# A change to a kernel

A Trainium2 kernel in raw Bass. Each change is traced through the code before it is run; then its result is given, and at the end why.

## The inputs

From the reference program:

~~~python
D_MODEL = 1024
BATCH = 1
SEQ = 1024
DEPTH = 1
CHUNK = 64
POOL_WIDTH = D_MODEL // 2
POOL_WINDOWS = (2, 4, 8, 16)
N_POOL_GROUPS = len(POOL_WINDOWS)
POOL_GROUP = POOL_WIDTH // N_POOL_GROUPS
ATTN_WIDTH = D_MODEL - POOL_WIDTH
HEAD_DIM = 64
N_HEADS = ATTN_WIDTH // HEAD_DIM
Q_BLOCK = 128
IN_WIDTH = POOL_WIDTH + 3 * ATTN_WIDTH + N_HEADS
N_EXPERTS = 32
TOP_K = 4
D_EXPERT = D_MODEL
SWIGLU_LIMIT = 7.0
SWIGLU_ALPHA = 1.702
EXPERT_BLOCK = 128
RMS_EPS = 1e-5
kernel_name = 'hybrid_pool_fox_moe_block'
_drawn_inputs = setup_inputs
def setup_inputs(seed: int = 0) -> dict:
    key = jax.random.key(seed)
    ks = jax.random.split(key, 16)
    f32 = jnp.float32
    L = DEPTH
    def nrm(k, shape, scale):
        return jax.random.normal(k, shape, f32) * scale
    return {
        'x': nrm(ks[0], (BATCH, SEQ, D_MODEL), 1.0),
        'g_mix': 1.0 + nrm(ks[1], (L, D_MODEL), 0.05),
        'w_in': nrm(ks[2], (L, D_MODEL, IN_WIDTH), D_MODEL ** -0.5),
        'b_forget': 2.0 + nrm(ks[3], (L, N_HEADS), 0.5),
        'w_pool': nrm(ks[4], (L, N_POOL_GROUPS, POOL_GROUP, POOL_GROUP), POOL_GROUP ** -0.5),
        'pool_scale': 1.0 + nrm(ks[5], (L, POOL_WIDTH), 0.1),
        'w_out': nrm(ks[6], (L, D_MODEL, D_MODEL), D_MODEL ** -0.5),
        'g_ffn': 1.0 + nrm(ks[7], (L, D_MODEL), 0.05),
        'w_router': nrm(ks[8], (L, D_MODEL, N_EXPERTS), D_MODEL ** -0.5),
        'b_router': nrm(ks[9], (L, N_EXPERTS), 0.01),
        'w_up': nrm(ks[10], (L, N_EXPERTS, D_MODEL, 2 * D_EXPERT), D_MODEL ** -0.5),
        'b_up': nrm(ks[11], (L, N_EXPERTS, 2 * D_EXPERT), 0.01),
        'w_down': nrm(ks[12], (L, N_EXPERTS, D_EXPERT, D_MODEL), D_EXPERT ** -0.5),
        'b_down': nrm(ks[13], (L, N_EXPERTS, D_MODEL), 0.01),
        'g_final': 1.0 + nrm(ks[14], (D_MODEL,), 0.05),
    }
def setup_inputs(seed=0):
    import zlib
    import numpy as np
    out = dict(_drawn_inputs(seed))
    spreads = {}
    factors = {'b_up': 8.0, 'b_down': 8.0}
    for name, (base, spread) in spreads.items():
        noise = np.random.default_rng([zlib.crc32(name.encode()), seed]).standard_normal(out[name].shape)
        drawn = base * np.exp(spread * noise) if base else spread * noise
        out[name] = __import__('jax').numpy.asarray(drawn.astype(out[name].dtype))
    for name, factor in factors.items():
        out[name] = (out[name] * factor).astype(out[name].dtype)
    return out
~~~

## The kernel

This version passes the check below. Parts that the changes do not touch are left out, as marked.

~~~python
from contextlib import ExitStack, nullcontext
import numpy as np
import concourse.bass as bass
from concourse import mybir
F32 = mybir.dt.float32
F32R = mybir.dt.float32r
BF16 = mybir.dt.bfloat16
I32 = mybir.dt.int32
U32 = mybir.dt.uint32
ALU = mybir.AluOpType
ACT = mybir.ActivationFunctionType
AX = mybir.AxisListType
P = 128
D = 1024
S = 1024
KT = D // P
# ... lines 17 to 23 left out
NE = 32
TOPK = 4
EPS = 1e-5
LIMIT = 7.0
ALPHA = 1.702
NEG = -1.0e30
CW = 512
NCH = 6
SLOTS = 160
MAX_ITEMS = 57 + 4
ITEMS = 64
WIDTHS = (128, 136, 152, SLOTS)
# ... lines 36 to 42 left out
    def take(self, name, shape, dt, at=None):
        size = 1
        for n in shape[1:]:
            size *= n
        size *= 2 if dt == BF16 else 4
        off = self.at if at is None else at
        if at is None:
            self.at += (size + 31) // 32 * 32
            assert self.at <= self.end, (name, self.at, self.end)
        return self.nc.alloc_sbuf_tensor_at(name, shape, dt, offset=off)
def build(nc, x, g_mix, w_in, b_forget, w_pool, pool_scale, w_out, g_ffn, w_router, b_router,
          w_up, b_up, w_down, b_down, g_final, ident_in, out):
    ctx = ExitStack()
    with ctx:
        def sem(name):
            return ctx.enter_context(nc.semaphore(name))
# ... lines 59 to 68 left out
        raw = [keep.take(f"weights{i}", [P, KT, CW], F32) for i in range(NCH)]
        raw_r = [keep.take(f"weights{i}_r", [P, KT, CW], F32R, at=raw_at + 4 * KT * CW * i) for i in range(NCH)]
# ... lines 71 to 73 left out
        ident = keep.take("ident", [P, P], F32)
        identb = keep.take("identb", [P, P], BF16)
        one = keep.take("one", [P, 1], F32)
# ... lines 77 to 82 left out
        psum = [ps[:, i * 512:(i + 1) * 512] for i in range(8)]
        psum2 = [ps[:, i * 1024:(i + 1) * 1024] for i in range(4)]
        s_raw = [sem(f"chunk_landed{i}") for i in range(NCH)]
        s_pd = sem("item_chunk_used")
# ... lines 87 to 182 left out
        def quarter(t, q):
            return t[:, 2 * q:2 * q + 2, :]
# ... lines 185 to 196 left out
        with nc.Block() as block:
# ... lines 198 to 291 left out
            def evac(eng, n):
                eng.wait_ge(s_g, n + 1)
                if N_U <= n < N_Q:
                    g, half = divmod(n - N_U, 2)
                    if g >= 2:
                        eng.wait_ge(s_uv, POOL_DONE[g - 2])
                    dst = ubuf[g % 2][:, PAD + half * 512:PAD + half * 512 + 512]
                else:
                    if n >= 4:
                        eng.wait_ge(s_st[n % 4], stored_before(n))
                    dst = stage[n % 4][:]
                if n % 2 == 0:
                    eng.activation(dst, psum[n % 4][:], ACT.Copy).then_inc(s_ge[0], 1)
                else:
                    eng.tensor_copy(dst, psum[n % 4][:]).then_inc(s_ge[1], 1)
# ... lines 307 to 317 left out
            def _(act):
# ... lines 319 to 322 left out
                def squares(i):
# ... lines 324 to 328 left out
                    act.activation(rst[:, i:i + 1], ssq[:, i:i + 1], ACT.Sqrt, bias=epsb[:],
                                   scale=1.0 / D).then_inc(s_sq, 1)
# ... lines 331 to 359 left out
                def pool_out(g):
                    for half in range(2):
# ... lines 362 to 364 left out
                        act.activation(pout[g % 2][:, half * 512:half * 512 + 512], psum[6 + half][:], ACT.Copy,
                                       scale=psc[:, g:g + 1]).then_inc(s_pe, 1)
# ... lines 367 to 385 left out
            def _(dve):
# ... lines 387 to 417 left out
                for half in range(2):
                    dve.wait_ge(s_fa, half + 1)
                    dve.scalar_tensor_tensor(out=fz[:, half * 512:half * 512 + 512], in0=psum[6 + half][0:NH, :], scalar=bfc[:],
                                             in1=fln[:, half * 512:half * 512 + 512], op0=ALU.add, op1=ALU.add).then_inc(s_fv, 1)
                dve.wait_ge(s_fv, 2)
                dve.scalar_tensor_tensor(out=fabs[:], in0=fz[:], scalar=-1.0, in1=fz[:],
                                         op0=ALU.mult, op1=ALU.max).then_inc(s_fv, 1)
                def forget_cumulate():
                    dve.wait_ge(s_fa, 4)
                    dve.scalar_tensor_tensor(out=fabs[:], in0=fz[:], scalar=0.0, in1=fln[:],
                                             op0=ALU.min, op1=ALU.subtract).then_inc(s_fv, 1)
                    dve.wait_ge(s_fv, 4)
                    dve.tensor_scalar(fln[:], fabs[:], -1.0, None, ALU.mult).then_inc(s_fx, 1)
                    dve.wait_ge(s_fx, 1)
                    dve.tensor_tensor_scan(negc[:], fln[:], fln[:], 0.0, ALU.add, ALU.max).then_inc(s_fv, 1)
                dve.wait_ge(s_rc, PAD)
                cnt = 4
                for g in range(NG):
# ... lines 436 to 442 left out
                    for lev in range(g + 1):
# ... lines 444 to 448 left out
                        dve.tensor_tensor(dst[:, PAD:], src[:, PAD:], src[:, PAD - w:PAD + S - w],
                                          ALU.add).then_inc(s_uv, 1)
# ... lines 451 to 454 left out
                    dve.scalar_tensor_tensor(out=other[:, PAD:], in0=src[:, PAD:], scalar=1.0 / w,
                                             in1=u[:, PAD:], op0=ALU.mult, op1=ALU.subtract).then_inc(s_uv, 1)
                    cnt += 1
                    dve.wait_ge(s_uv, cnt)
                    dve.tensor_tensor(src[:, PAD:PAD + w - 1], src[:, PAD:PAD + w - 1], rc[:, 0:w - 1], ALU.mult).then_inc(s_uv, 1)
                    cnt += 1
                    dve.wait_ge(s_uv, cnt)
                    dve.tensor_tensor(other[:, PAD:PAD + w - 1], src[:, PAD:PAD + w - 1],
                                      u[:, PAD:PAD + w - 1], ALU.subtract).then_inc(s_uv, 1)
# ... lines 464 to 468 left out
                for n in range(N_Q, GRP):
# ... lines 470 to 475 left out
                    if n == N_Q + 8:
                        dve.wait_ge(s_nh, 1)
                        dve.tensor_tensor(ncl[:], negc[:], nch[:].bitcast(F32), ALU.subtract).then_inc(s_nl, 1)
# ... lines 479 to 635 left out
        with nc.Block() as block:
            @block.sync
            def _(sp):
# ... lines 639 to 641 left out
                sp.dma_start(gfr[:], g_ffn.to_broadcast([P, D])).then_inc(s_mc, 16)
                for half in range(2):
                    sp.dma_start(raw[4 + half][:], pro_chunks[4 + half]).then_inc(s_wo[half], 16)
# ... lines 645 to 654 left out
            def evac_pt(eng, j, n, parity):
                for tb, k0, blocks in banks(n):
# ... lines 657 to 662 left out
                    if parity == 0:
                        eng.activation(dst, src, ACT.Copy).then_inc(s_E[0], 1)
# ... lines 665 to 667 left out
            def _(act):
                act.sem_inc(s_P[0], P_AHEAD[0])
                act.sem_inc(s_P[1], P_AHEAD[1])
                act.sem_inc(s_E[0], 1)
# ... lines 672 to 677 left out
                def round_y(j, part):
                    act.wait_ge(s_yT[part], j + 1)
                    act.activation(four_tiles(ya_hi, j, part), psum[5 + part][:].rearrange("p (a b t) -> p a b t", a=2, b=2),
                                   ACT.Copy).then_inc(s_yh[part], 1)
                exp(0, 0)
                exp(0, 1)
                with act.Fori(0, NH // 2) as j:
                    for n in range(QT):
# ... lines 686 to 692 left out
                        if n == 5:
                            act.wait_ge(s_mc, 32)
                            act.activation(yp_hi[:, bass.ds(j, 1), :], ypool[:, bass.ds(j, 1), :], ACT.Copy).then_inc(s_oh, 1)
                        if n in (9, 13):
# ... lines 697 to 699 left out
                            act.activation(raw_r[half][:, q, :], raw[4 + half][:, q, :], ACT.Copy).then_inc(s_oh, 1)
                round_y(NH // 2 - 1, INNER)
            @block.vector
            def _(dve):
                dve.sem_inc(s_E[1], 1)
                dve.sem_inc(s_yl[OUTER], 1)
                dve.sem_inc(s_yl[INNER], 1)
                dve.sem_inc(s_Oy, 1)
# ... lines 708 to 715 left out
                def y_rows(j, n):
# ... lines 717 to 719 left out
                    dve.tensor_scalar(ytok[:, qi, h2 * HD:(h2 + 1) * HD], psum[7][:, 0:HD], rrs[:, n:n + 1], None,
                                      ALU.mult).then_inc(s_Oy, 1)
                def rest_y(j, part):
                    dve.wait_ge(s_yh[part], j + 1)
                    dve.tensor_tensor(four_tiles(ya_lo, j, part), psum[5 + part][:].rearrange("p (a b t) -> p a b t", a=2, b=2),
                                      four_tiles(ya_hi, j, part).bitcast(F32), ALU.subtract).then_inc(s_yl[part], 1)
                for n in (0, 1, 2):
                    neg_max(0, n)
                with dve.Fori(0, NH // 2) as j:
                    for n in range(QT):
# ... lines 730 to 743 left out
                        if n == 7:
                            dve.wait_ge(s_oh, 3 * j + 1)
                            dve.tensor_tensor(yp_lo[:, bass.ds(j, 1), :], ypool[:, bass.ds(j, 1), :],
                                              yp_hi[:, bass.ds(j, 1), :].bitcast(F32), ALU.subtract).then_inc(s_ol, 1)
                        if n in (11, 15):
# ... lines 749 to 751 left out
                            dve.tensor_tensor(raw_r[4 + half][:, q, :], raw[4 + half][:, q, :],
                                              raw_r[half][:, q, :].bitcast(F32), ALU.subtract).then_inc(s_ol, 1)
# ... lines 754 to 757 left out
            def _(pe):
                pe.sem_inc(s_T, 6)
                pe.sem_inc(s_O, 4)
# ... lines 761 to 839 left out
        s_dl = sem("disp_landed")
        BIGI = 4096
        DISP_CONSTS = 8 + NFULL + len(WIDTHS)
        xr = [m.take(f"x_res{i}", [P, D], F32) for i in range(2)]
        x2 = [m.take(f"x2_{i}", [P, D], F32) for i in range(4)]
        h2r = [m.take(f"h2_row{i}", [P, D], F32) for i in range(4)]
# ... lines 846 to 854 left out
        sqd = m.take("x2_square_dump", [P, D], BF16)
        rst2 = m.take("x2_rstd", [P, NT], F32)
        gsum = m.take("gate_sum", [P, NT, 2], F32)
        ohe = m.take("one_hot", [P, TOPK, NE], F32)
# ... lines 859 to 864 stand in the diff
        s_x2 = sem("x2_done")
        s_xs = sem("x2_squares")
# ... lines 867 to 877 left out
        s_b0 = sem("b_down_zeroed")
        s_bh = sem("b_down_rounded")
# ... lines 880 to 888 left out
        tbf = m.take("item_base", [P, ITEMS], F32)
        nit = m.take("class_last", [NE, NCLS + 2], I32)
# ... lines 891 to 896 stand in the diff
        gq = m.take("count_over", [NE, NFULL], F32)
        hx = m.take("class_below", [NE, NCLS + 1], F32)
# ... lines 899 to 905 left out
        part = m.take("last_part", [NE, ITEMS], F32)
# ... lines 907 to 913 left out
        xg = m.take("xg", [P, KT, SLOTS], F32)
        gl = m.take("glu", [P, 4, SLOTS], F32)
        sg = m.take("glu_sigmoid", [P, 4, SLOTS], F32)
        ln_ = m.take("lin", [P, 4, SLOTS], F32)
        tm = m.take("glu_lin", [P, 4, SLOTS], F32)
# ... lines 919 to 921 left out
        whi = [m.take(f"w_down_rounded{i}", [P, KT, CW], F32R) for i in range(2)]
        ac = [m.take(f"acc{i}", [P, D], F32, at=raw_at + 4 * D * i) for i in range(NT)]
        uh_at = m.at
        uh = m.take("hidden_r", [P, KT, P], F32R)
# ... lines 926 to 929 left out
        dump = m.take("final_dump", [P, D], BF16, at=rows_at)
        sel = m.take("select", [P, NT, 2 * P], BF16)
        pcol = m.take("position_col", [P, NT], F32)
        selx = m.take("expert_select", [P, P], F32R)
# ... lines 934 to 940 left out
        m.at = yp_at + 4 * 4 * S
        ul_at = m.at
# ... lines 943 to 948 stand in the diff
        s_pc = sem("position_col_done")
        s_sel = sem("select_done")
# ... lines 951 to 954 left out
        s_xt = sem("x_transposed")
        s_xe = [sem("xg_even_done"), sem("xg_odd_done")]
        s_gn = sem("gate_next_done")
        s_cur = sem("index_gate_now")
# ... lines 959 to 964 stand in the diff
        s_wb = sem("w_down_rest_done")
        s_rd = sem("rest_products")
        s_uh = sem("hidden_r_done")
        s_ul = sem("hidden_rest_done")
# ... lines 969 to 971 left out
        s_bs = sem("expert_select_done")
# ... lines 973 to 978 left out
        s_fo = sem("final_rows")
        s_fs = sem("final_stored")
# ... lines 981 to 986 stand in the diff
            def last_item(eng):
                return eng.value_load(nit[0:1, NCLS:NCLS + 1], min_val=NCLS - 1, max_val=MAX_ITEMS)
            def by_width(eng, ends, item):
                last_narrow = eng.value_load(nit[0:1, NCLS + 1:], min_val=1, max_val=MAX_ITEMS)
                first = 0
                for w, last, blocks in zip((P, *WIDTHS), (last_narrow, *ends), (1, 2, 2, 2, 2)):
                    with eng.Fori(first, last) as i:
                        item(i, w, blocks)
                    first = last
            def before_last(eng, i, w, n_items):
                return eng.If(i + 1 < n_items) if w == WIDTHS[-1] else nullcontext()
            def x_evac(eng, i, parity, blocks=2):
                for r in range(parity, 4, 2):
                    eng.wait_ge(s_xt, 4 * i + r + 1)
                    for b in range(blocks):
                        dst = xg[:, 2 * r:2 * r + 2, b * P:b * P + BLK[b]]
                        src = psum[4 + r][:, 2 * b * P:2 * (b + 1) * P].rearrange("p (k t) -> p k t", k=2)[:, :, 0:BLK[b]]
                        if parity == 0:
                            last = eng.activation(dst, src, ACT.Copy)
                        else:
                            last = eng.tensor_copy(dst, src)
                    last.then_inc(s_xe[parity], 1)
            @block.sync
            def _(sp):
                for i in range(NT):
# ... lines 1012 to 1014 left out
                    if i == 1:
                        sp.dma_start(wr[:], w_router[0].rearrange("(k p) e -> p k e", p=P)).then_inc(s_mc, 16)
                        sp.dma_start(brr[:], b_router.to_broadcast([P, NE])).then_inc(s_mc, 16)
# ... lines 1018 to 1023 stand in the diff
                e0 = sp.value_load(tab[0:1, 0:1], min_val=0, max_val=NE - 1)
                for c in range(NCH):
                    if c == 1:
                        n_items = sp.value_load(nit[0:1, NCLS - 1:NCLS], min_val=NE, max_val=MAX_ITEMS)
                    sp.dma_start(raw[c][:], item_chunk(e0, c)).then_inc(s_raw[c], 16)
                with sp.Fori(0, n_items - 1) as i:
                    e = sp.value_load(tab[0:1, bass.ds(i + 1, 1)], min_val=0, max_val=NE - 1)
                    for c in range(NCH):
                        sp.wait_ge(s_pd, i * NCH + (c + 1))
                        sp.dma_start(raw[c][:], item_chunk(e, c)).then_inc(s_raw[c], 16)
                sp.wait_ge(s_sd, n_items)
                sp.dma_start(gfin[:], g_final.unsqueeze(0).to_broadcast([P, D])).then_inc(s_gf, 16)
                last = last_item(sp)
                for i in range(NT):
                    if i % 4 == 0:
                        sp.wait_ge(s_pd, last * NCH + (1 + i // 4))
# ... lines 1040 to 1044 left out
            def _(pool):
                pool.iota(ioe[:], pattern=[[1, NE]], base=0, channel_multiplier=0,
# ... lines 1047 to 1053 stand in the diff
                pool.affine_select(out=tri[:], in_=onb[:], pattern=[[1, P]], compare_op=ALU.is_gt, fill=0.0,
                                   base=0, channel_multiplier=-1).then_inc(s_dc, 1)
# ... lines 1056 to 1063 left out
                for q, w in enumerate(WIDTHS[:-1]):
# ... lines 1065 to 1071 left out
                for i in range(NT):
# ... lines 1073 to 1079 left out
                    pool.dma_start(h2g_d[i * P:(i + 1) * P, 0:D], h2r[i % 4][:]).then_inc(s_hs[i % 4], 16)
# ... lines 1081 to 1093 left out
                pool.sem_inc(s_sd, 1)
# ... lines 1095 to 1102 left out
                with pool.Fori(0, n_items - 1) as i:
# ... lines 1104 to 1107 left out
                    for b in range(2):
                        pool.indirect_dma_start(out=acc_d, out_offset=bass.IndirectOffsetOnAxis(ap=ixc[0:BLK[b], b:b + 1], axis=0),
                                                in_=yr[b][0:BLK[b], :], in_offset=None, bounds_check=last_row,
                                                oob_is_err=False, compute_op=ALU.add).then_inc(s_sc, 16)
                    pool.wait_ge(s_sc, i * 32 + 32)
                    pool.sem_inc(s_sd, 1)
                pool.wait_ge(s_cur, n_items + 1)
                pool.wait_ge(s_pd, last * NCH + 3)
# ... lines 1116 to 1128 left out
            def _(act):
                def root(i):
# ... lines 1131 to 1135 left out
                    act.activation(tiny[:, 4:5], tiny[:, 3:4], ACT.Sqrt, bias=epsb[:], scale=1.0 / D).then_inc(s_xs, 1)
                def h2_t(i, b):
# ... lines 1138 to 1140 left out
                    act.activation(h2t[i % 2][:, 4 * b:4 * b + 4, :], psum[4 + b][:].rearrange("p (k t) -> p k t", k=4),
                                   ACT.Copy).then_inc(s_te, 1)
                def h2_rows(i):
                    act.wait_ge(s_xi, i + 1)
                    act.activation(h2r[i % 4][:], h2r[i % 4][:], ACT.Copy, scale=rst2[:, i:i + 1]).then_inc(s_h2, 1)
# ... lines 1146 to 1158 left out
                for i in range(NT):
                    last = act.activation(gall[:, i, :], ex[:, i, :], ACT.Copy, accum_out=gsum[:, i, 0:1])
                last.then_inc(s_ex, 1)
                act.wait_ge(s_gv, 2)
# ... lines 1163 to 1188 stand in the diff
                    act.wait_ge(s_rd, 2 * item + 2)
                    for j in range(4):
                        q = slice(32 * j, 32 * j + 32)
                        last = act.activation(yr[1][0:32, 256 * j:256 * j + 256], psum[1][q, 0:256], ACT.Copy, scale=gc[q, 1:2])
                    return last
                def y_evac(i, w):
# ... lines 1195 to 1198 left out
                    for c in (4, 5):
                        act.wait_ge(s_pd, i * NCH + (c + 1))
                        for q in range(2):
                            last = act.activation(yr[0][:, (c - 4) * 512 + q * 256:(c - 4) * 512 + q * 256 + 256],
                                                  psum[2 * (c % 2)][:, q * 256:q * 256 + 256], ACT.Copy, scale=gc[:, 0:1])
                            if q == 0:
# ... lines 1205 to 1211 stand in the diff
                def row_scale(source, j):
                    if j >= 1:
# ... lines 1214 to 1217 left out
                    act.activation(fs[:, NT + 2 + j:NT + 3 + j], fs[:, j:j + 1], ACT.Sqrt, bias=epsb[:],
                                   scale=1.0 / D).then_inc(s_fa2, 1)
# ... lines 1220 to 1233 left out
            def _(dve):
# ... lines 1235 to 1239 left out
                def residual(i, half):
# ... lines 1241 to 1245 left out
                    dve.tensor_tensor(x2[i % 4][:, c], psum[2 * (i % 2) + half][:], xr[i % 2][:, c], ALU.add).then_inc(s_x2, 1)
                def scaled(i, half):
# ... lines 1248 to 1251 left out
                    dve.tensor_tensor(h2r[i % 4][:, c], x2[i % 4][:, c], gfr[:, c], ALU.mult).then_inc(s_hg, 1)
# ... lines 1253 to 1255 left out
                def choose(i):
# ... lines 1257 to 1259 left out
                    dve.scalar_tensor_tensor(out=lg[:, i, :], in0=psum[6 + i % 2][:, 0:NE], scalar=rst2[:, i:i + 1], in1=brr[:],
                                             op0=ALU.mult, op1=ALU.add).then_inc(s_rv, 1)
# ... lines 1262 to 1271 left out
                    with nc.allow_low_precision(reason="a sum of four values that are 0 or 1, one at most 1"):
                        dve.tensor_reduce(msk[:, i, :], ohe[:].rearrange("p j e -> p e j"), AX.X, ALU.add).then_inc(s_rv, 1)
# ... lines 1274 to 1291 left out
                dve.tensor_tensor(ex[:], lg[:], top8[:, :, 0:1].to_broadcast([P, NT, NE]), ALU.subtract).then_inc(s_gl, 1)
# ... lines 1293 to 1306 left out
                dve.tensor_tensor(ex[:], ex[:], msk[:], ALU.mult).then_inc(s_gv, 1)
# ... lines 1308 to 1332 left out
                dve.tensor_scalar(nit[:, NCLS + 1:], cb[:, 0:1], -1.0, None, ALU.add)
# ... lines 1334 to 1338 left out
                done(dve.scalar_tensor_tensor(out=pm, in0=psum[0][:, 0:NT * NE], scalar=1.0, in1=mk,
                                              op0=ALU.add, op1=ALU.mult))
                dve.tensor_scalar(pm, pm, -1.0, None, ALU.add)
                dve.wait_ge(s_dp, 5)
                done(dve.tensor_copy(tab[:], psum[4][:, 0:ITEMS]))
                done(dve.tensor_scalar(tbf[:], psum[4][:, ITEMS:2 * ITEMS], NOBODY, None, ALU.add))
                dve.sem_inc(s_tb, 1)
                def bias_tables():
                    dve.wait_ge(s_dp, 4)
# ... lines 1348 to 1354 stand in the diff
                dve.sem_inc(s_hf, 1)
                dve.memset(gn[:], 0.0).then_inc(s_gn, 1)
                def position_col(i, blocks):
                    slots = P if blocks == 1 else SLOTS
                    e = dve.value_load(tab[0:1, bass.ds(i, 1)], min_val=0, max_val=NE - 1)
                    dve.wait_ge(s_ip, i + 1)
                    dve.tensor_scalar(pcol[:].unsqueeze(2), posm[:, :, bass.ds(e, 1)], tbf[:, bass.ds(i, 1)], None,
                                      ALU.subtract).then_inc(s_pc, 1)
# ... lines 1363 to 1366 left out
                def index(i, blocks):
                    token = psum[4][:, 0:2 * blocks].rearrange("p (b a) -> p b a", a=2)
                    dve.wait_ge(s_ip, i + 2)
                    dve.tensor_scalar(ixs[:, 0:blocks], token[:, :, 0], float(BIGI), None, ALU.add).then_inc(s_is, 1)
                    dve.wait_ge(s_is, i + 1)
                    dve.tensor_tensor(ixn[:, 0:blocks], ixs[:, 0:blocks], token[:, :, 1], ALU.add).then_inc(s_ix, 1)
                def x_in(i, blocks):
# ... lines 1374 to 1377 left out
                    dve.tensor_copy(gn[:, 0:1], rows[0][:, bass.ds(e + D, 1)]).then_inc(s_gn, 2 // blocks)
                    if blocks == 2:
                        for j in range(4):
                            last = dve.tensor_copy(gn[32 * j:32 * j + 32, 1:2], rows[1][0:32, bass.ds(e + D, 1)])
                        last.then_inc(s_gn, 1)
# ... lines 1383 to 1395 stand in the diff
                    if c in GLU:
                        dve.wait_ge(s_hf, 2 * i + part + 1)
                        for t in range(4):
                            last = dve.tensor_scalar(gl[:, t, 0:w], psum[2 * (c % 2) + t // 2][:, (t % 2) * w:(t % 2 + 1) * w],
                                                     bup[:, 4 * part + t, bass.ds(e, 1)], LIMIT, ALU.add, ALU.min)
                        last.then_inc(s_evd, 1)
                        return
                    for t in range(4):
                        last = dve.tensor_scalar(ln_[:, t, 0:w], psum[2 * (c % 2) + t // 2][:, (t % 2) * w:(t % 2 + 1) * w],
                                                 bup[:, KT + 4 * part + t, bass.ds(e, 1)], LIMIT + 1.0, ALU.add, ALU.min)
                    last.then_inc(s_evd, 1)
                    dve.wait_ge(s_evd, 4 * i + c + 1)
                    dve.scalar_tensor_tensor(out=tm[:, :, 0:w], in0=ln_[:, :, 0:w], scalar=1.0 - LIMIT, in1=gl[:, :, 0:w],
                                             op0=ALU.max, op1=ALU.mult).then_inc(s_tm, 1)
                    dve.wait_ge(s_tm, 2 * i + part + 1)
                    dve.wait_ge(s_sg, 2 * i + part + 1)
                    dve.tensor_tensor(hid[:, 4 * part:4 * part + 4, 0:w], tm[:, :, 0:w], sg[:, :, 0:w],
                                      ALU.mult).then_inc(s_hf, 1)
# ... lines 1414 to 1422 left out
                dve.tensor_copy(gn[:, 0:1], rows[0][:, bass.ds(e + D, 1)]).then_inc(s_gn, 1)
                x_evac(dve, 0, 1, 1)
                dve.wait_ge(s_rw[1], 16)
                dve.wait_ge(s_zy, 2)
                def item(i, w, blocks):
# ... lines 1428 to 1433 stand in the diff
                    dve.wait_ge(s_ye, 4 * i + 1)
                    dve.wait_ge(s_eva, 2 * i + 2)
                    dve.wait_ge(s_gn, 2 * i + 2)
# ... lines 1437 to 1462 stand in the diff
                    dve.wait_ge(s_fa2, 2 * j + 2)
                    dve.reciprocal(fs[:, 2 * NT + 4 + j:2 * NT + 5 + j], fs[:, NT + 2 + j:NT + 3 + j]).then_inc(s_fr, 1)
                    dve.wait_ge(s_fr, j + 1)
                    dve.scalar_tensor_tensor(out=dst, in0=src, scalar=fs[:, 2 * NT + 4 + j:2 * NT + 5 + j],
                                             in1=gfin[:], op0=ALU.mult, op1=ALU.mult).then_inc(s_fo, 1)
# ... lines 1468 to 1474 left out
                dve.tensor_tensor(yr[1][0:BLK[1], :], yr[1][0:BLK[1], :], arow[1][0:BLK[1], :], ALU.add).then_inc(s_fy, 1)
                for half in range(2):
                    dve.wait_ge(s_pd, last * NCH + (half + 5))
                    h = slice(half * 512, half * 512 + 512)
                    dve.scalar_tensor_tensor(out=yr[0][:, h], in0=psum[2 * half][:], scalar=gc[:, 0:1], in1=arow[0][:, h],
                                             op0=ALU.mult, op1=ALU.add).then_inc(s_fy, 1)
# ... lines 1481 to 1483 left out
            def _(pe):
                pe.wait_ge(s_mc, 32)
                def out_proj(i, half, between):
# ... lines 1487 to 1492 left out
                    for k in range(KT):
                        hi = yp_hi[:, k, tok] if k < 4 else ya_hi[:, k - 4, tok]
                        lo = yp_lo[:, k, tok] if k < 4 else ya_lo[:, k - 4, tok]
# ... lines 1496 to 1547 left out
                    last = pe.matmul(o, tri[:], msk[:, i, :], start=(i == 0), stop=True)
                last.then_inc(s_dp, 1)
# ... lines 1550 to 1556 stand in the diff
                pe.wait_ge(s_dv, N_ROW)
                pe.matmul(psum[4][:, 0:2 * ITEMS], onf[0:NE, :], row2[:].rearrange("e a i -> e (a i)"), start=True,
                          stop=True).then_inc(s_dp, 1)
                def index_product(i, blocks):
                    pe.wait_ge(s_sel, i + 1)
                    for b in range(blocks):
# ... lines 1563 to 1566 left out
                def x_rows_ready(i):
                    for b in range(2):
                        pe.wait_ge(s_rw[b], 16 * i + 16)
                    pe.wait_ge(s_ix, i + 1)
                def x_transpose(k, blocks=2):
                    for b in range(blocks):
                        c = (2 * b + k % 2) * P
                        last = pe.transpose(psum[4 + k // 2][:, c:c + P], rows[b][:, k * P:(k + 1) * P], ident[:])
                    if k % 2 == 1:
                        last.then_inc(s_xt, 1)
                def group(i, w, c):
                    if c == 0:
                        pe.wait_ge(s_eva, 2 * i + 1)
                        pe.wait_ge(s_xe[0], 2 * i + 2)
                        pe.wait_ge(s_xe[1], 2 * i + 2)
                    elif c == 1:
                        pe.wait_ge(s_eva, 2 * i + 2)
                    else:
                        pe.wait_ge(s_evd, 4 * i + c - 1)
                    pe.wait_ge(s_raw[c], 16 * i + 16)
                    for t in range(4):
                        o = psum[2 * (c % 2) + t // 2][:, (t % 2) * w:(t % 2 + 1) * w]
                        for k in range(KT):
# ... lines 1590 to 1595 stand in the diff
                        for j in range(4):
                            c, n = 4 + j // 2, 256 * (j % 2)
                            last = pe.matmul(psum[1][32 * j:32 * j + 32, 0:256], hid[:, k, P:], raw[c][:, k, n:n + 256],
                                             start=(k == 0), stop=False)
                    if part == 1:
                        for j in range(4):
# ... lines 1602 to 1636 stand in the diff
                pe.wait_ge(s_tb, 1)
                ends = class_ends(pe)
# ... lines 1639 to 1641 left out
                for k in range(KT):
                    x_transpose(k, 1)
                pe.wait_ge(s_bt, 1)
                def item(i, w, blocks):
                    group(i, w, 0)
                    group(i, w, 1)
# ... lines 1648 to 1653 stand in the diff
                        x_rows_ready(i + 1)
                    else:
                        with pe.If(i + 1 < n_items):
# ... lines 1657 to 1663 stand in the diff
def kernel(**inputs):
    import concourse.bacc as bacc
# ... lines 1666 to 1672 left out
    args.append(nc.dram_tensor("out_0", (1, S, D), F32, kind="ExternalOutput").ap())
# ... lines 1674 to 1676 left out
~~~

## The check

Each version is built for the chip and then run in the instruction-level simulator with its race detector on. The run must end, and the outputs must be finite and agree with the reference within bounds. A version can fail by a data race, a semaphore race, a deadlock, NaN or inf, wrong values, a read of memory that it has not written, or a refusal by the build. The simulator fills memory that was never written with NaN and refuses most reads of bytes that still belong to an earlier tile. The race detector takes semaphore waits and drains, with what follows from them, as order. Queue order serves between TensorE's matmuls and transposes, except in the row-tile case below; on another engine it does not order a compute instruction's write after an earlier compute instruction's read, whatever the distance. It also counts as data races, when nothing orders them, two engines on one PSUM bank and 32-partition quadrant, reads included; two matmuls from different row tiles of one tiling mode into one bank and quadrant; and two Pool instructions in which different Q7 cores both read or both write the same 16 partitions, the cores being counted from each operand's start partition. A wait on an engine's compute instruction covers its earlier compute instructions. Most reads of SBUF or PSUM bytes last written under another tensor's name are refused, padding included.

## Change 1, to the kernel above

~~~diff
--- before.py
+++ after.py
@@ -859,6 +859,7 @@
         gall = m.take("gates_dense", [P, NT, NE], F32)
         bdn = m2.take("b_down_sb", [P, D], F32)
         ioe = m.take("iota_e", [P, NE], F32)
+        bu2 = m.take("b_up_second_part", [P, D], F32)
         s_io = sem("iota_e_set")
         s_xr = [sem(f"x_res_landed{i}") for i in range(2)]
         s_og = sem("out_proj_done")
@@ -891,6 +892,7 @@
         bup = m.take("b_up_t", [P, 2 * KT, NE], F32)
         bdn_at = m.at
         bdn_r = m.take("b_down_split", [P, D], F32R)
+        bur = m.take("b_up_split", [P, D], F32R)
         pme = m.take("expert_rows", [P, NE], F32)
         moe_at = m.at
         sm = m.take("small", [NE, 8], F32)
@@ -943,6 +945,8 @@
         ul = m.take("hidden_rest", [P, KT, P], F32R)
         arow = [m.take(f"acc_rows{b}", [P, D], F32, at=raw_at + 4 * (KT * CW * 2 + D * b)) for b in range(2)]
         yr = [m.take(f"y_rows{b}", [P, D], F32) for b in range(2)]
+        xl = m.take("xg_rest", [P, KT, P], F32R)
+        xh = m.take("xg_rounded", [P, KT, P], F32R)
         BLK = (P, SLOTS - P)
         s_z = sem("rows_select_zeroed")
         s_zy = sem("y_zeroed")
@@ -959,6 +963,9 @@
         s_evd = sem("up_evacuated")
         s_eva = sem("down_evacuated")
         s_sg = sem("sigmoid_done")
+        s_xh = sem("xg_rounded_done")
+        s_xl = sem("xg_rest_done")
+        s_ht = sem("hidden_transposed")
         s_tm = sem("glu_lin_done")
         s_hf = sem("hidden_done")
         s_wa = sem("w_down_rounded")
@@ -981,6 +988,9 @@
         s_po = sem("last_rows_stored")
         s_gf = sem("g_final_landed")
         GLU = (0, 2)
+        def as_rows(t):
+            return t[:].rearrange("p a s -> p (a s)")[:, 0:CW]
+        gl_rows, sg_rows, ln_rows, tm_rows = as_rows(gl), as_rows(sg), as_rows(ln_), as_rows(tm)
         with nc.Block() as block:
             def class_ends(eng):
                 return [eng.value_load(nit[0:1, c:c + 1], min_val=c + 2, max_val=MAX_ITEMS) for c in range(NCLS)]
@@ -1018,6 +1028,8 @@
                         sp.dma_start(bul[:], b_up[0]).then_inc(s_dl, 16)
                         for r in range(2):
                             sp.dma_start(bdn[r * NE:(r + 1) * NE, :], b_down[0]).then_inc(s_dl, 16)
+                            sp.dma_start(bu2[r * NE:(r + 1) * NE, 0:CW], b_up[0, :, CW:D]).then_inc(s_dl, 16)
+                            sp.dma_start(bu2[r * NE:(r + 1) * NE, CW:], b_up[0, :, D + CW:]).then_inc(s_dl, 16)
                 sp.wait_ge(s_ex, 3)
                 sp.dma_start(h2g_d.rearrange("(i p) r -> p i r", p=P)[:, :, D:ROW], gall[:]).then_inc(s_gs, 16)
                 sp.wait_ge(s_tb, 1)
@@ -1047,7 +1059,8 @@
                           allow_small_or_imprecise_dtypes=True).then_inc(s_io, 1)
                 pool.wait_ge(s_io, 1)
                 pool.memset(bdn[2 * NE:, :], 0.0).then_inc(s_b0, 1)
-                pool.wait_ge(s_b0, 1)
+                pool.memset(bu2[2 * NE:, :], 0.0).then_inc(s_b0, 1)
+                pool.wait_ge(s_b0, 2)
                 pool.memset(onf[:], 1.0).then_inc(s_dc, 1)
                 pool.memset(onb[:], 1.0).then_inc(s_dc, 1)
                 pool.wait_ge(s_dc, 2)
@@ -1163,26 +1176,47 @@
                 for i in range(NT):
                     last = act.activation(gall[:, i, :], ex[:, i, :], ACT.Copy, scale=gsum[:, i, 1:2])
                 last.then_inc(s_ex, 1)
-                act.wait_ge(s_b0, 1)
-                act.wait_ge(s_dl, 48)
+                act.wait_ge(s_b0, 2)
+                act.wait_ge(s_dl, 112)
                 act.wait_ge(s_og, 2 * NT)
                 act.activation(bdn_r[:], bdn[:], ACT.Copy).then_inc(s_bh, 1)
+                act.activation(bur[:, 0:CW], bu2[:, 0:CW], ACT.Copy).then_inc(s_bh, 1)
+                act.activation(bur[:, CW:], bu2[:, CW:], ACT.Identity, bias=one[:]).then_inc(s_bh, 1)
                 act.sem_inc(s_eva, 2)
                 act.sem_inc(s_ye, 1)
                 act.wait_ge(s_tb, 1)
                 ends = class_ends(act)
                 n_items = ends[-1]
-                def round_weights(i, c):
+                def round_weights(i, c, quarters=range(4)):
                     act.wait_ge(s_raw[c], 16 * i + 16)
-                    for q in range(4):
-                        act.activation(quarter(whi[c - 4], q), quarter(raw[c], q), ACT.Copy).then_inc(s_wa, 1)
+                    for q in quarters:
+                        act.activation(quarter(whi[c % 2], q), quarter(raw[c], q), ACT.Copy).then_inc(s_wa, 1)
                 def round_hidden(i, part):
                     act.wait_ge(s_hf, 2 * i + part + 2)
                     act.activation(uh[:, 4 * part:4 * part + 4, :], hid[:, 4 * part:4 * part + 4, 0:P], ACT.Copy).then_inc(s_uh, 1)
-                def sigmoids(i, w):
-                    for part, c in enumerate(GLU):
-                        act.wait_ge(s_evd, 4 * i + c + 1)
-                        act.activation(sg[:, :, 0:w], gl[:, :, 0:w], ACT.Sigmoid, scale=ALPHA).then_inc(s_sg, 1)
+                def sigmoid(i, part, w):
+                    act.wait_ge(s_evd, 4 * i + GLU[part] + 1)
+                    act.activation(sg[:, :, 0:w], gl[:, :, 0:w], ACT.Sigmoid, scale=ALPHA).then_inc(s_sg, 1)
+                def narrow_item(i):
+                    act.wait_ge(s_xe[1], 2 * i + 2)
+                    act.activation(xh[:], xg[:, :, 0:P], ACT.Copy).then_inc(s_xh, 1)
+                    round_weights(i, 2)
+                    sigmoid(i, 0, P)
+                    round_weights(i, 3)
+                    round_hidden(i, 0)
+                    act.wait_ge(s_evd, 4 * i + 3)
+                    act.activation(sg_rows, gl_rows, ACT.Sigmoid, scale=ALPHA).then_inc(s_sg, 1)
+                    act.wait_ge(s_pd, NCH * i + 3)
+                    round_weights(i, 4)
+                    act.wait_ge(s_pd, NCH * i + 4)
+                    round_weights(i, 5, range(2))
+                    act.wait_ge(s_ht, i + 1)
+                    act.activation(uh[:, 4:, :], psum[1][:].rearrange("p (k t) -> p k t", k=4), ACT.Copy).then_inc(s_uh, 1)
+                    round_weights(i, 5, range(2, 4))
+                def wide_item(i, w):
+                    act.sem_inc(s_wa, 8)
+                    for part in range(2):
+                        sigmoid(i, part, w)
                         round_weights(i, 4 + part)
                         round_hidden(i, part)
                 def y_rest(item):
@@ -1205,7 +1239,10 @@
                                 last.then_inc(s_ye, 2)
                         last.then_inc(s_eva, 1)
                 def item(i, w, blocks):
-                    sigmoids(i, w)
+                    if w == P:
+                        narrow_item(i)
+                    else:
+                        wide_item(i, w)
                     with before_last(act, i, w, n_items):
                         x_evac(act, i + 1, 0, blocks)
                         y_evac(i, w)
@@ -1348,7 +1385,10 @@
                     dve.tensor_copy(bup[:, 0:KT, :], psum[2][:, 0:KT * NE].rearrange("p (t e) -> p t e", t=KT))
                     dve.tensor_scalar(bup[:, KT:, :], psum[2][:, KT * NE:].rearrange("p (t e) -> p t e", t=KT), 1.0, None, ALU.add)
                     dve.tensor_tensor(pme[:], ident[:, 0:NE], ident[:, NE:2 * NE], ALU.add)
-                    dve.wait_ge(s_bh, 1)
+                    dve.wait_ge(s_bh, 3)
+                    dve.tensor_tensor(bur[NE:2 * NE, 0:CW], bu2[NE:2 * NE, 0:CW], bur[NE:2 * NE, 0:CW].bitcast(F32), ALU.subtract)
+                    dve.scalar_tensor_tensor(out=bur[NE:2 * NE, CW:], in0=bu2[NE:2 * NE, CW:], scalar=1.0,
+                                             in1=bur[NE:2 * NE, CW:].bitcast(F32), op0=ALU.add, op1=ALU.subtract)
                     done(dve.tensor_tensor(bdn_r[NE:2 * NE, :], bdn[NE:2 * NE, :], bdn_r[NE:2 * NE, :].bitcast(F32), ALU.subtract))
                     dve.sem_inc(s_bt, 1)
                 dve.sem_inc(s_cur, 1)
@@ -1383,13 +1423,31 @@
                     x_evac(dve, i, 1, blocks)
                 def weight_rest(i, c, quarters):
                     for q in quarters:
-                        dve.wait_ge(s_wa, 8 * i + 4 * (c - 4) + q + 1)
-                        dve.tensor_tensor(quarter(raw_r[c], q), quarter(raw[c], q), quarter(whi[c - 4], q).bitcast(F32),
+                        dve.wait_ge(s_wa, 16 * i + 4 * (c - 2) + q + 1)
+                        dve.tensor_tensor(quarter(raw_r[c], q), quarter(raw[c], q), quarter(whi[c % 2], q).bitcast(F32),
                                           ALU.subtract).then_inc(s_wb, 1)
                 def hidden_rest(i, part):
                     dve.wait_ge(s_uh, 2 * i + part + 1)
                     h = slice(4 * part, 4 * part + 4)
                     dve.tensor_tensor(ul[:, h, :], hid[:, h, 0:P], uh[:, h, :].bitcast(F32), ALU.subtract).then_inc(s_ul, 1)
+                def second_part_rows(i):
+                    dve.wait_ge(s_pd, i * NCH + 3)
+                    dve.wait_ge(s_hf, 2 * i + 2)
+                    dve.tensor_scalar(gl_rows, psum[0][:], LIMIT, None, ALU.min).then_inc(s_evd, 1)
+                    weight_rest(i, 4, range(4))
+                    dve.wait_ge(s_pd, i * NCH + 4)
+                    dve.tensor_scalar(ln_rows, psum[2][:], LIMIT + 1.0, None, ALU.min).then_inc(s_evd, 1)
+                    dve.wait_ge(s_evd, 4 * i + 4)
+                    dve.scalar_tensor_tensor(out=tm_rows, in0=ln_rows, scalar=1.0 - LIMIT, in1=gl_rows,
+                                             op0=ALU.max, op1=ALU.mult).then_inc(s_tm, 1)
+                    dve.wait_ge(s_tm, 2 * i + 2)
+                    dve.wait_ge(s_sg, 2 * i + 2)
+                    dve.tensor_tensor(ln_rows, tm_rows, sg_rows, ALU.mult).then_inc(s_hf, 1)
+                    weight_rest(i, 5, range(2))
+                    dve.wait_ge(s_uh, 2 * i + 2)
+                    dve.tensor_tensor(ul[:, 4:, :], psum[1][:].rearrange("p (k t) -> p k t", k=4), uh[:, 4:, :].bitcast(F32),
+                                      ALU.subtract).then_inc(s_ul, 1)
+                    weight_rest(i, 5, range(2, 4))
                 def evac(i, w, c, e):
                     dve.wait_ge(s_pd, i * NCH + (c + 1))
                     part = c // 2
@@ -1428,6 +1486,12 @@
                     e = dve.value_load(tab[0:1, bass.ds(i, 1)], min_val=0, max_val=NE - 1)
                     with before_last(dve, i, w, n_items):
                         position_col(i + 1, blocks)
+                    if w == P:
+                        dve.wait_ge(s_xh, i + 1)
+                        dve.tensor_tensor(xl[:], xg[:, :, 0:P], xh[:].bitcast(F32), ALU.subtract).then_inc(s_xl, 1)
+                        weight_rest(i, 2, range(3))
+                    else:
+                        dve.sem_inc(s_wb, 8)
                     evac(i, w, 0, e)
                     dve.tensor_copy(selx[:], pme[:, bass.ds(e, 1)].to_broadcast([P, P])).then_inc(s_bs, 1)
                     dve.wait_ge(s_sd, i + 1)
@@ -1437,26 +1501,24 @@
                     dve.wait_ge(s_ix, i + 1)
                     dve.tensor_copy(ixc[:], ixn[:])
                     dve.tensor_copy(gc[:], gn[:]).then_inc(s_cur, 1)
+                    if w == P:
+                        weight_rest(i, 2, range(3, 4))
+                        weight_rest(i, 3, range(4))
                     with before_last(dve, i, w, n_items):
                         index(i + 1, blocks)
-                    for c in range(1, 4):
-                        evac(i, w, c, e)
-                        if c == 1:
-                            if w == P:
-                                weight_rest(i, 4, range(4))
-                            hidden_rest(i, 0)
-                        elif c == 2:
-                            if w == P:
-                                weight_rest(i, 5, range(4))
-                        elif w == P:
-                            hidden_rest(i, 1)
-                        else:
-                            for part in range(2):
-                                dve.wait_ge(s_rd, 2 * i + part + 1)
-                                for down in (4, 5):
-                                    weight_rest(i, down, range(2 * part, 2 * part + 2))
-                                if part == 0:
-                                    hidden_rest(i, 1)
+                    evac(i, w, 1, e)
+                    hidden_rest(i, 0)
+                    if w == P:
+                        second_part_rows(i)
+                    else:
+                        evac(i, w, 2, e)
+                        evac(i, w, 3, e)
+                        for part in range(2):
+                            dve.wait_ge(s_rd, 2 * i + part + 1)
+                            for down in (4, 5):
+                                weight_rest(i, down, range(2 * part, 2 * part + 2))
+                            if part == 0:
+                                hidden_rest(i, 1)
                     with before_last(dve, i, w, n_items):
                         x_in(i + 1, blocks)
                 def scaled_rows(dst, src, j):
@@ -1550,7 +1612,7 @@
                 pe.wait_ge(s_dv, N_CLS)
                 pe.matmul(psum[3][0:NE, 0:NCLS], trif[0:NE, 0:NE], cc[:], start=True, stop=True)
                 pe.matmul(psum[3][0:NE, NCLS:2 * NCLS], onf[0:NE, 0:NE], cc[:], start=True, stop=True).then_inc(s_dp, 1)
-                pe.wait_ge(s_dl, 48)
+                pe.wait_ge(s_dl, 112)
                 for t in range(2 * KT):
                     last = pe.transpose(psum[2][:, t * NE:(t + 1) * NE], bul[:, t * P:(t + 1) * P], ident[0:NE, 0:NE])
                 last.then_inc(s_dp, 1)
@@ -1590,6 +1652,43 @@
                             last = pe.matmul(o, raw[c][:, k, t * P:(t + 1) * P], xg[:, k, 0:w],
                                              start=(k == 0), stop=(k == KT - 1))
                     last.then_inc(s_pd, 1)
+                def row_group(i, c):
+                    o, lo = psum[2 * (c % 2)][:], raw_r[c]
+                    pe.wait_ge(s_evd, 4 * i + c - 1)
+                    if c == 2:
+                        pe.wait_ge(s_xl, i + 1)
+                        pe.wait_ge(s_bs, i + 1)
+                    for k in range(KT):
+                        if k % 2 == 0:
+                            pe.wait_ge(s_wb, 16 * i + 4 * (c - 2) + k // 2 + 1)
+                        pe.matmul(o, xh[:, k, :], whi[c % 2][:, k, :], start=(k == 0), stop=False)
+                        pe.matmul(o, xh[:, k, :], lo[:, k, :], start=False, stop=False)
+                        pe.matmul(o, xl[:, k, :], whi[c % 2][:, k, :], start=False, stop=False)
+                    pe.matmul(o, selx[:], bur[:, (c - 2) * CW:(c - 1) * CW], start=False, stop=True).then_inc(s_pd, 1)
+                def narrow_down(i, blocks):
+                    for part in range(2):
+                        for c in (4, 5):
+                            o, lo = psum[2 * (c % 2)][:], raw_r[c]
+                            if part == 0:
+                                pe.wait_ge(s_evd, 4 * i + c - 1)
+                            if c == 4:
+                                pe.wait_ge(s_ul, 2 * i + part + 1)
+                            for k in range(4 * part, 4 * part + 4):
+                                if part == 0:
+                                    x_transpose(k + 4 * (c - 4), blocks)
+                                if k % 2 == 0:
+                                    pe.wait_ge(s_wb, 16 * i + 4 * (c - 2) + k // 2 + 1)
+                                pe.matmul(o, uh[:, k, :], whi[c % 2][:, k, :], start=(k == 0), stop=False)
+                                pe.matmul(o, uh[:, k, :], lo[:, k, :], start=False, stop=False)
+                                pe.matmul(o, ul[:, k, :], whi[c % 2][:, k, :], start=False, stop=False)
+                            if part == 0 and c == 4:
+                                pe.wait_ge(s_hf, 2 * i + 3)
+                                for j in range(4):
+                                    last = pe.transpose(psum[1][:, j * P:(j + 1) * P], ln_rows[:, j * P:(j + 1) * P], ident[:])
+                                last.then_inc(s_ht, 1)
+                            if part == 1:
+                                pe.matmul(o, selx[:], bdn_r[:, (c - 4) * CW:(c - 3) * CW], start=False, stop=True).then_inc(s_pd, 1)
+                    pe.sem_inc(s_rd, 2)
                 def rest_product(i, part):
                     pe.wait_ge(s_hf, 2 * i + part + 2)
                     for k in range(4 * part, 4 * part + 4):
@@ -1602,35 +1701,32 @@
                             last = pe.matmul(psum[1][32 * j:32 * j + 32, 0:256], selx[:, 0:32].bitcast(F32),
                                              bdn_r[:, 256 * j:256 * j + 256].bitcast(F32), start=False, stop=True)
                     last.then_inc(s_rd, 1)
-                def split_down(i, w, blocks, x_next):
+                def wide_down(i, blocks, x_next):
                     for c in (4, 5):
                         pe.wait_ge(s_raw[c], 16 * i + 16)
                     pe.wait_ge(s_bs, i + 1)
                     for part in range(2):
-                        if w > P:
-                            if part == 0:
-                                pe.wait_ge(s_evd, 4 * i + 3)
-                            rest_product(i, part)
+                        if part == 0:
+                            pe.wait_ge(s_evd, 4 * i + 3)
+                        rest_product(i, part)
                         pe.wait_ge(s_ul, 2 * i + part + 1)
                         for c in (4, 5):
                             if part == 0:
                                 pe.wait_ge(s_evd, 4 * i + c - 1)
                             for k in range(4 * part, 4 * part + 4):
                                 if k % 2 == 0:
-                                    pe.wait_ge(s_wa, 8 * i + 4 * (c - 4) + k // 2 + 1)
+                                    pe.wait_ge(s_wa, 16 * i + 4 * (c - 2) + k // 2 + 1)
                                 if part == 0 and x_next:
                                     x_transpose(k + 4 * (c - 4), blocks)
-                                pe.matmul(psum[2 * (c % 2)][:], uh[:, k, :], whi[c - 4][:, k, :], start=(k == 0), stop=False)
-                                pe.matmul(psum[2 * (c % 2)][:], ul[:, k, :], whi[c - 4][:, k, :], start=False, stop=False)
-                    for c, part in ((4, 0), (5, 0), (4, 1), (5, 1)) if w > P else ((4, 0), (4, 1), (5, 0), (5, 1)):
+                                pe.matmul(psum[2 * (c % 2)][:], uh[:, k, :], whi[c % 2][:, k, :], start=(k == 0), stop=False)
+                                pe.matmul(psum[2 * (c % 2)][:], ul[:, k, :], whi[c % 2][:, k, :], start=False, stop=False)
+                    for c, part in ((4, 0), (5, 0), (4, 1), (5, 1)):
                         o = psum[2 * (c % 2)][:]
-                        pe.wait_ge(s_wb, 8 * i + (4 * part + 2 * (c - 3) if w > P else 4 * (c - 3)))
+                        pe.wait_ge(s_wb, 16 * i + 8 + 4 * part + 2 * (c - 3))
                         for k in range(4 * part, 4 * part + 4):
                             pe.matmul(o, uh[:, k, :], raw_r[c][:, k, :], start=False, stop=False)
                         if part == 1:
                             pe.matmul(o, selx[:], bdn_r[:, (c - 4) * CW:(c - 3) * CW], start=False, stop=True).then_inc(s_pd, 1)
-                    if w == P:
-                        pe.sem_inc(s_rd, 2)
                 pe.sem_inc(s_ip, 1)
                 pe.wait_ge(s_z, 3)
                 index_product(0, 1)
@@ -1648,6 +1744,12 @@
                     with before_last(pe, i, w, n_items):
                         pe.wait_ge(s_ye, 4 * i + 1)
                         index_product(i + 1, blocks)
+                    if w == P:
+                        row_group(i, 2)
+                        row_group(i, 3)
+                        x_rows_ready(i + 1)
+                        narrow_down(i, blocks)
+                        return
                     group(i, w, 2)
                     group(i, w, 3)
                     if w < WIDTHS[-1]:
@@ -1657,7 +1759,7 @@
                             x_rows_ready(i + 1)
                             for k in range(KT):
                                 x_transpose(k)
-                    split_down(i, w, blocks, w < WIDTHS[-1])
+                    wide_down(i, blocks, w < WIDTHS[-1])
                 by_width(pe, ends, item)
 _INS = ["x", "g_mix", "w_in", "b_forget", "w_pool", "pool_scale", "w_out", "g_ffn", "w_router", "b_router",
         "w_up", "b_up", "w_down", "b_down", "g_final"]
~~~

### Trace

1. Hunks in order.
- `bu2` [P,1024] F32 and `bur` F32R are new; `xl` and `xh` [P,8,128] F32R are new; semaphores `s_xh`, `s_xl`, `s_ht` are new.
- `as_rows` gives [P,512] views of `gl`, `sg`, `ln_`, `tm`.
- SP issues four more DMAs on `s_dl`. Pool zeroes `bu2[64:]`, so `s_b0` reaches 2.
- ACT rounds `bur`, `s_bh` reaches 3, and `narrow_item` and `wide_item` replace `sigmoids`. `s_wa` gets 16 per item.
- DVE splits `bur`, computes `xl`, uses `second_part_rows`, and `s_wb` gets 16 per item.
- PE gets `row_group` (banks 0, 2), `narrow_down` (banks 0, 1, 2, and 4 to 7) and `wide_down`.

2. Setup counts. `s_dl`: one `bul` plus two rounds of three DMAs is 7 × 16 = 112, which matches both waits. `s_b0` is 2 and `s_bh` is 3. DVE waits for 3 before its subtracts, and the final `done(...)` on `bdn_r` covers the two `bur` writes before `dve.sem_inc(s_bt, 1)`. PE has `pe.wait_ge(s_bt, 1)`.

3. Are the biases right? Chunks 2 and 3 are GLU part 1 and linear part 1: `b_up[0, :, CW:D]` and `b_up[0, :, D + CW:]`. The linear half gets +1 through `ACT.Identity, bias=one[:]`, and the low rows hold (b + 1) minus the rounded value. Rows 64 up become 1 in that half, but `pme` is a sum of two identity column blocks, so it is zero there and `selx` removes them. DVE clamps with `LIMIT + 1.0` and then `1.0 - LIMIT`, as `evac` does. The values agree.

4. Operands. `whi[c % 2]` maps 4→0, 5→1, 2→0, 3→1. `xh`, `xl`, `whi`, `raw_r`, `selx` and `bur` are all F32R. A row view is 512 fp32, one bank. The transposes take F32 `ln_rows` and F32 `ident`. `psum[1]` as [P,4,128] fits `uh[:, 4:, :]`. DVE takes one PSUM input per instruction.

5. Counts for a narrow item i. `s_wa`: 4 for each of chunks 2, 3, 4, 5, making 16. `weight_rest` waits 16i + 4(c−2) + q + 1: 1 to 4, 5 to 8, 9 to 12, 13 to 16 at i = 0. `s_wb` follows. `s_evd`: evac 0, evac 1, `gl_rows`, `ln_rows`, making 4. `s_hf`: 2i+2 and 2i+3. `s_uh` and `s_ul`: two each. A wide item adds 8 + 8 to both `s_wa` and `s_wb`; its PE waits 10, 12, 14, 16 meet DVE's order c4, c5, c4, c5.

6. Is there a cycle? PE `row_group(i,2)` needs `s_xl`, `s_bs`, and `s_wb` 16i+4. DVE reaches the last after `index`, which needs `s_ip` i+3, given by PE before `row_group`. `second_part_rows` waits `s_pd` 6i+3, ACT then needs `s_evd` 4i+3, and DVE's `s_wa` 16i+9 follows from ACT's wait on the same `s_pd`. PE waits `s_hf` 2i+3, which needs `s_sg` 2i+2, issued earlier. Part 1 needs `s_ul` 2i+2 from `s_uh` from `s_ht`, given in part 0. No cycle appears in these lines.

7. Reuse of bytes. `whi[0]` for chunk 4 waits `s_pd` 6i+3, after PE's reads and, through `s_wb`, DVE's. `whi[1]` for chunk 5 waits 6i+4. The next item's chunk 2 follows `y_evac`, which waits the last `s_pd`. `gl_rows` waits `s_hf` 2i+2, after `tm`'s read of `gl`. `sg_rows` waits `s_evd` 4i+3, behind that. `ul` and `xl` rewrites sit behind PE's reads by `s_pd`. Bank 1 is read by ACT, then DVE after `s_uh`, and PE goes on only after `s_ul`. Bank 0 is rewritten after `s_evd` 4i+3, bank 2 after 4i+4.

8. `xg` to `xh`. The new instruction is `act.activation(xh[:], xg[:, :, 0:P], ACT.Copy)`, reading all eight planes. Who wrote them? In `x_evac` parity 0 is ACT: r = 0 and 2, planes 0, 1, 4, 5, incrementing `s_xe[0]`. Parity 1 is DVE: planes 2, 3, 6, 7, incrementing `s_xe[1]`. The only wait before the read is `act.wait_ge(s_xe[1], 2 * i + 2)`. It covers DVE's planes. What covers ACT's own?

9. Candidates for an indirect order. DVE's `x_evac` waits only `s_xt` from PE, so `s_xe[1]` does not follow from ACT's copy. PE waits `s_xe[0]` in `group(i, w, 0)`, but ACT waits on nothing PE gives after that before reading `xg`. For i ≥ 1, `y_evac(i-1)` stands between, with waits `s_pd` 6(i−1)+5 and +6, which PE gives without waiting for `x_evac(act, i, 0)`. For i = 0, ACT's prologue call of `x_evac` is in left-out lines; `group(0, P, 0)` needs `s_xe[0]` at 2, so ACT wrote those planes. By the printed lines, the order is only ACT's queue.

10. Does queue order suffice? The Trainium skill's VectorE page states that a same-engine read after write needs a semaphore, and that a ScalarE result used by the next ScalarE op as its scale was read stale. The kernel follows this elsewhere: `dve.wait_ge(s_evd, 4 * i + 4)` before reading `ln_rows`, and `dve.wait_ge(s_tm, 2 * i + 2)` before `tm_rows`, both on the engine's own increments. So planes 4 and 5, written by the r = 2 copy, are read by `xh` with no wait between. The later `xg` overwrite is safe: PE waits `s_xl`, which followed `s_xh`, before its transposes.

11. Remaining place: `dve.sem_inc(s_wb, 8)` on a wide item. PE may still be waiting `s_wb` at 16i for item i−1, and the previous `weight_rest` increments come from DVE instructions. The start of `x_in` is left out, so it stays undecided; it comes late in the run. `act.sem_inc(s_wa, 8)` is closed by `y_evac`, whose `s_pd` waits follow all earlier `s_wa` waits.

12. Space: four 4096-byte tensors are added, and the pool bounds are in left-out lines, so no total can be formed.

13. Weighing. Values, counts and the waiting graph hold. The first weak place is item 0: ACT reads its own even planes of `xg` with only `s_xe[1]` waited. That is present on every schedule unless a left-out prologue line waits on `s_xe[0]`, or the detector accepts queue order for a read after a write. The possible early satisfaction of `s_wb` ranks after it. The forecast is a data race on `xg`, with moderate confidence.

Verdict before the run: it fails with a data race (chance of passing: 42 in 100).

### Result

The version failed with a data race.

~~~text
RaceCondition: Single-core race (core 0)
READ(xg_3001) without proper synchronization with prior op WRITE(xg_3001) which is Activation instruction #287, but this READ is only synchronized with Activation instructions through #286.
Prior Instruction I-3550 : ACT Activation wait:S[x_transposed]>=1 out=[dt.float32@xg_3001_set:[[1280, 128], [160, 2], [1, 128]]] in=[dt.float32@ps_set+2048:[[4096, 128], [1, 256]], 0, 1, 0] func=ActivationFunctionType.Copy  update:S[xg_even_done]++1
Current Instruction I-3573 : ACT Activation wait:S[xg_odd_done]>=R[Activation_tmp_3570] out=[dt.float32r@xg_rounded_3037_set:[[1024, 128], [1, 1024]]] in=[dt.float32@xg_3001_set:[[1280, 128], [160, 8], [1, 128]], 0, 1, 0] func=ActivationFunctionType.Copy  update:S[xg_rounded_done]++1
  F
~~~

## Trying a fix

Steps 8 to 10 found it. I-3573, the `xh` copy, reads eight planes of xg_3001; I-3550 is ACT's r = 0 copy (#287, planes 0 and 1), while ACT is synchronized through #286. ACT must wait on `s_xe[0]`. Step 11's early `dve.sem_inc(s_wb, 8)` also lacks a printed order.

~~~diff
--- before.py
+++ after.py
@@ -1199,4 +1199,5 @@
                     act.activation(sg[:, :, 0:w], gl[:, :, 0:w], ACT.Sigmoid, scale=ALPHA).then_inc(s_sg, 1)
                 def narrow_item(i):
+                    act.wait_ge(s_xe[0], 2 * i + 2)
                     act.wait_ge(s_xe[1], 2 * i + 2)
                     act.activation(xh[:], xg[:, :, 0:P], ACT.Copy).then_inc(s_xh, 1)
@@ -1492,4 +1493,5 @@
                         weight_rest(i, 2, range(3))
                     else:
+                        dve.wait_ge(s_pd, i * NCH + 1)
                         dve.sem_inc(s_wb, 8)
                     evac(i, w, 0, e)
~~~

ACT's two even-plane copies bring `s_xe[0]` to 2i + 2 before `narrow_item(i)`, so the wait is met and covers both. The `s_pd` wait repeats the one in `evac(i, w, 0, e)`; PE gives it after all its `s_wb` waits of item i - 1 and needs nothing later from DVE. No count or space changes. The main risk is a later race or a wrong value that this first failure hid. Chance of passing: 77 in 100.

The patched version passed the check.

The run confirms that the patched version passes; it was not run on a chip. The `s_xe[0]` wait cures the fault. It gives up only the overlap of ACT's `xh` copy with its own even-plane copies. The `s_pd` wait before `dve.sem_inc(s_wb, 8)` only repeats, a little earlier, the one in `evac(i, w, 0, e)`; no run tested it alone, so its need is not proven. Moving the `sem_inc` behind that `evac` would serve as well.

## Why change 1 failed

The deciding rule is the check's: waits and drains, with what follows from them, are order; queue order serves between TensorE's matmuls and transposes, except in the row-tile case, and not between ACT's compute instructions, of which one here writes bytes that a later one reads. Before the change, PE's `group(i, w, 0)` was the first printed reader of a new item's `xg`, and it waits for both `s_xe[0]` and `s_xe[1]`. The new ACT read took over only one of these waits.

For the chip the case is unclear. The Trainium skill (VectorE) reports stale same-engine reads, a ScalarE accumulator used as the next op's `scale` included. It also reports that one intervening DVE op removed them. Between the r = 0 write and the `xh` read stands at least the r = 2 copy; the page's measurements are of other cases than this one. The failing version was not run on a chip.

The trace in hindsight. The forecast of the trace was right. Steps 8 to 10 decided it. Step 10 singles out planes 4 and 5; the message reports the write of planes 0 and 1, unordered likewise.

Step 6 is false: "DVE reaches the last after `index`". `weight_rest(i, 2, range(3, 4))`, which brings `s_wb` to 16i+4, stands before `index(i + 1, blocks)`. No cycle follows either way.

Step 9's item 0 rested on a left-out prologue; the message settles that no wait there covers the r = 0 copy. Step 11's early `s_wb` increment stays undecided, since its `x_in` lines are left out and the failing run stopped at the race on `xg`. In the patched version `dve.sem_inc(s_wb, 8)` follows a wait for `s_pd` 6i+1, which PE gives after its `s_wb` waits of item i−1. The increment is then ordered after those waits, and so is safe for them.

To carry over. When a change adds a read of a whole buffer whose planes two engines fill under separate semaphores, check that each writer's writes are ordered before the read by a wait or a drain, or by what follows from one, the reading engine's own earlier writes included.
